# A change to a kernel

A Trainium2 kernel in Tile for eight cores. Each change is traced through the code before it is run; then its result is given, and at the end why.

## The inputs

From the reference program:

~~~python
D_MODEL = 1024
BATCH = 1
SEQ = 1024
DEPTH = 1
GLA_HEADS = 4
GLA_DK = D_MODEL // 2 // GLA_HEADS
GLA_DV = D_MODEL // GLA_HEADS
GLA_RANK = 16
GLA_GATE_NORM = 16.0
GDN_HEADS = 8
GDN_DK = D_MODEL // GDN_HEADS
GDN_DV = D_MODEL // GDN_HEADS
CONV_K = 4
CHUNK = 64
D_FF = 4 * D_MODEL
EPS = 1e-6
GLA_QK = GLA_HEADS * GLA_DK
GLA_V = GLA_HEADS * GLA_DV
GDN_QK = GDN_HEADS * GDN_DK
GDN_V = GDN_HEADS * GDN_DV
GDN_CONV_DIM = 2 * GDN_QK + GDN_V
IN_WIDTHS = (GLA_QK, GLA_QK, GLA_V, GLA_V, GLA_RANK,
             GDN_CONV_DIM, GDN_V, GDN_HEADS, GDN_HEADS,
             D_MODEL, D_MODEL)
IN_DIM = 2 * GLA_QK + 2 * GLA_V + GLA_RANK + GDN_CONV_DIM + GDN_V + 2 * GDN_HEADS + 2 * D_MODEL
kernel_name = 'hybrid_gla_gdn_gated_merge_block'
_drawn_inputs = setup_float32
def setup_float32(seed: int = 0) -> dict:
    key = jax.random.key(0)
    ks = jax.random.split(key, 24)
    L, D = DEPTH, D_MODEL
    f32 = jnp.float32
    def nrm(k, shape, scale):
        return jax.random.normal(k, shape, f32) * scale
    def gain(k, n):
        return 1.0 + 0.02 * jax.random.normal(k, (L, n), f32)
    dt = jnp.exp(jax.random.uniform(ks[13], (L, GDN_HEADS), f32, np.log(1e-3), np.log(1e-1)))
    return {
        'x': jax.random.normal(ks[0], (BATCH, SEQ, D), f32),
        'c': jax.random.normal(ks[1], (BATCH, D), f32),
        'ada_w': nrm(ks[2], (L, D, 6 * D), D ** -0.5),
        'ada_b': nrm(ks[3], (L, 6 * D), 0.02),
        'pre_mix_w': gain(ks[4], D),
        'post_mix_w': gain(ks[5], D),
        'pre_mlp_w': gain(ks[6], D),
        'post_mlp_w': gain(ks[7], D),
        'w_in': nrm(ks[8], (L, D, IN_DIM), D ** -0.5),
        'gla_w_lr': nrm(ks[9], (L, GLA_RANK, GLA_QK), GLA_RANK ** -0.5),
        'gla_b_lr': nrm(ks[10], (L, GLA_QK), 0.1),
        'gla_onorm_w': gain(ks[11], GLA_DV),
        'gdn_conv_w': nrm(ks[12], (L, CONV_K, GDN_CONV_DIM), CONV_K ** -0.5),
        'gdn_a_log': jnp.log(jax.random.uniform(ks[14], (L, GDN_HEADS), f32, 1.0, 16.0)),
        'gdn_dt_bias': dt + jnp.log(-jnp.expm1(-dt)),
        'gdn_onorm_w': gain(ks[15], GDN_DV),
        'w_branch_gla': nrm(ks[16], (L, GLA_V, D), GLA_V ** -0.5),
        'w_branch_gdn': nrm(ks[17], (L, GDN_V, D), GDN_V ** -0.5),
        'w_out': nrm(ks[18], (L, D, D), D ** -0.5),
        'mlp_w1': nrm(ks[19], (L, D, D_FF), D ** -0.5),
        'mlp_w2': nrm(ks[20], (L, D_FF, D), D_FF ** -0.5),
    }
def setup_float32(seed=0):
    import zlib
    import numpy as np
    out = dict(_drawn_inputs(seed))
    spreads = {}
    factors = {'pre_mix_w': 3.241,
     'post_mix_w': 4.996,
     'pre_mlp_w': 19.06,
     'post_mlp_w': 24.034,
     'gla_onorm_w': 31.208,
     'gdn_onorm_w': 32.409,
     'gla_b_lr': 3.012}
    for name, (base, spread) in spreads.items():
        noise = np.random.default_rng([zlib.crc32(name.encode()), seed]).standard_normal(out[name].shape)
        drawn = base * np.exp(spread * noise) if base else spread * noise
        out[name] = __import__('jax').numpy.asarray(drawn.astype(out[name].dtype))
    for name, factor in factors.items():
        out[name] = (out[name] * factor).astype(out[name].dtype)
    return out
def setup_inputs():
    return {k: jnp.asarray(v).astype(jnp.bfloat16) for k, v in setup_float32(0).items()}
~~~

## The kernel

This version passes the check below. Parts that the changes do not touch are left out, as marked.

~~~python
import ml_dtypes
import numpy as np
import concourse.bass as bass
from concourse import mybir
from concourse.libnrt import PhysicalAddress
from concourse.replica_groups import get_dma_mask_from_physical, logical_to_physical_core_id
AF = mybir.ActivationFunctionType
ALU = mybir.AluOpType
AX = mybir.AxisListType
BF = mybir.dt.bfloat16
F32 = mybir.dt.float32
DEBUG = None
EIGHT = ("core_a", "core_b", "hbm")
G8 = [list(range(8))]
def input_shard_spec():
    return {
        "x": (None, EIGHT, None),
        "c": (None, EIGHT),
        "ada_w": (None, EIGHT, None),
        "gla_w_lr": (None, None, ("core_a", "core_b")),
        "gla_b_lr": (None, ("core_a", "core_b")),
        "gla_onorm_w": (None, "hbm"),
        "gdn_a_log": (None, EIGHT),
        "gdn_dt_bias": (None, EIGHT),
    }
# ... lines 26 to 45 left out
def kernel(tc, ins, outs):
    nc = tc.nc
    V, A, PE, PL, SY = nc.vector, nc.scalar, nc.tensor, nc.gpsimd, nc.sync
    dep_sync = mybir.DependencyInfo(mybir.DependencyClass.Sync, mybir.DependencyReason.DATA)
    dep_order = mybir.DependencyInfo(mybir.DependencyClass.NoSync, mybir.DependencyReason.SCHED_ONLY)
    def after(a, b, sync=True):
        tc.add_manual_dep(a.ins, b.ins.name, dep_sync if sync else dep_order, reason="order")
    w_in = ins["w_in"]
    with (
        tc.sbuf_pool(name="sb", bufs=1) as sb,
        tc.sbuf_pool(name="wbig", bufs=7) as wb,
        tc.psum_pool(name="ps", bufs=1) as pp,
    ):
        def T(name, shape, dt=BF, tag=None, bufs=None):
            kw = {}
            if tag:
                kw["tag"] = tag
            if bufs:
                kw["bufs"] = bufs
            return sb.tile(shape, dt, name=name, **kw)
        def WB(name, shape):
            return wb.tile(shape, BF, name=name, tag="w")
        def P(shape=(128, 512), dt=F32):
            return pp.tile(list(shape), dt, name="pst", tag="b", bufs=4)
        def PF(shape=(128, 512), dt=F32):
            return pp.tile(list(shape), dt, name="psf", tag="f", bufs=2)
        def PM(shape=(128, 512), dt=F32):
            return pp.tile(list(shape), dt, name="psm", tag="m", bufs=2)
        def dump(name, ap, dt=None):
            if DEBUG is not None:
                d = nc.dram_tensor("dbg_" + name, list(ap.shape), ap.dtype, kind="Internal")
                SY.dma_start(out=d[:], in_=ap)
                DEBUG.append("dbg_" + name)
# ... lines 79 to 85 left out
        A.dma_start(out=ccol[:], in_=ins["c"][0].rearrange("(p o) -> p o", o=1))
        cb = T("cb", [128, 256 + 6 * 64])
        A.dma_start(out=cb[:], in_=dtb[:])
        ident, caus = cb[:, 0:128], cb[:, 128:256]
        ada = T("ada", [128, 2048], tag="ada1")
        SY.dma_start(out=ada[:], in_=ins["ada_w"][0, :, 0:2048])
        pid = SY.partition_id()
        pid2 = pid // 2
        prA = T("prA", [56, 128])
        prB = T("prB", [39, 128])
        def rows(t, src, r0, n):
            return SY.dma_start(out=t[r0:r0 + n, :], in_=src)
        rows(prA, ins["ada_b"][0].rearrange("(r c) -> r c", c=128), 0, 48)
        rows(prA, ins["pre_mix_w"][0].rearrange("(r c) -> r c", c=128), 48, 8)
        A.preload_act_table_set("silu_and_others")
        eps_c = T("eps_c", [128, 4], F32)
        PL.memset(eps_c[:, 0:1], 1e-6)
        PL.memset(eps_c[:, 1:2], -0.5)
        PL.memset(eps_c[:, 2:3], 1.0)
        nhalf = eps_c[:, 1:2]
        onesb = T("onesb", [128, 128])
        PL.memset(onesb[:], 1.0)
        def rsq(out, ss, scale, eps, n=1):
            if isinstance(eps, float) or n == 1:
                PL.tensor_scalar(out=out, in0=ss, scalar1=scale, scalar2=eps, op0=ALU.mult, op1=ALU.add)
            else:
                PL.tensor_scalar(out=out, in0=ss, scalar1=scale, scalar2=None, op0=ALU.mult)
                PL.tensor_tensor(out=out, in0=out, in1=eps, op=ALU.add)
            PL.tensor_tensor(out=out, in0=out, in1=nhalf.to_broadcast([128, n]) if n > 1 else nhalf, op=ALU.pow)
        def wslice(t, c0, off, n=128, k0=0, k1=8):
            return SY.dma_start(out=t[:, k0:k1, c0:c0 + n],
                                in_=w_in[0, 128 * k0:128 * k1, bass.ds(off, n) if not isinstance(off, int) else slice(off, off + n)]
                                .rearrange("(k p) n -> p k n", p=128))
        wpj = WB("wpj", [128, 8, 928])
        wvg, wgqk, wm = wpj[:, :, 0:416], wpj[:, :, 416:672], wpj[:, :, 672:928]
        def load_vg(k0):
            return [wslice(wvg, c0, off, 128, k0, k0 + 4)
                    for c0, off in ((0, pid * 128 + 1024), (128, pid * 128 + 2048), (256, pid * 128 + 6160))]
        load_vg(0)
        wslice(wvg, 384, 7184, 16)
        wslice(wvg, 400, 3072, 16)
        junk = T("junk", [128, 512])
        hown = T("hown", [128, 8, 128], tag="hown")
        ssx = T("ssx", [128, 1], F32)
        A.activation(hown[:].rearrange("p a b -> p (a b)"), xo[:], AF.Square, accum_out=ssx[:])
        sc = T("sc", [128, 1])
        A.activation(sc[:], ccol[:], AF.Silu)
        rx = T("rx", [128, 1], F32)
        rsq(rx[:], ssx[:], 1.0 / 1024, 1e-6)
        dg = T("dg", [128, 128])
        V.tensor_scalar(out=dg[:], in0=ident, scalar1=rx[:], scalar2=None, op0=ALU.mult)
        def mod_mm(pm, ada, c0):
            for j in range(16):
                PE.matmul(pm[:, c0 + j:c0 + j + 1], lhsT=ada[:, j * 128:(j + 1) * 128], rhs=sc[:], start=True, stop=True)
        pm1 = P()
        mod_mm(pm1, ada, 0)
# ... lines 142 to 153 left out
        ma1 = T("ma1", [128, 8, 16], F32)
        with tc.collective(replica_groups=G8, shared_outs=[hT[:], ma1[:]], sems=5) as cc:
            cc.remote_dma_broadcast_einops(ma1[:], mp1[:], remote_sem=cc.sems[4], repeat="R p f -> S p R f")
            for h in range(4):
                cc.remote_dma_broadcast_einops(hT[:, 2 * h:2 * h + 2], hown[:, 2 * h:2 * h + 2], remote_sem=cc.sems[h],
                                               repeat="R p k c -> S p k R c")
            cc.wait_inc(cc.sems[4], 16, acquire=[ma1[:]])
            for h in range(4):
                cc.wait_inc(cc.sems[h], 16, acquire=[hT[:, 2 * h:2 * h + 2]])
        pT = P([128, 128], BF)
        PE.transpose(pT[:, 0:56], prA[:], ident[0:56, 0:56])
        pcA = T("pcA", [128, 56], F32)
        V.tensor_copy(pcA[:], pT[:, 0:56])
# ... lines 167 to 172 left out
        V.tensor_reduce(out=mod1[:], in_=ma1[:].rearrange("p r b -> p b r"), axis=AX.X, op=ALU.add)
        V.tensor_add(mod1[:], mod1[:], pcA[:, 0:16])
        s1 = T("s1", [128, 8], F32)
        V.scalar_tensor_tensor(out=s1[:], in0=mod1[:, 8:16], scalar=1.0, in1=pcA[:, 48:56], op0=ALU.add, op1=ALU.mult)
# ... lines 177 to 187 left out
        for src, r0, n in ((ins["gdn_onorm_w"][0:1, :], 37, 1), (ins["gla_onorm_w"][0:1, :], 36, 1), (ins["gla_b_lr"][0:1, :], 38, 1),
                           (ins["pre_mlp_w"][0].rearrange("(r c) -> r c", c=128), 0, 8),
                           (ins["post_mix_w"][0].rearrange("(r c) -> r c", c=128), 8, 8),
                           (ins["post_mlp_w"][0].rearrange("(r c) -> r c", c=128), 16, 8)):
# ... lines 192 to 194 left out
        def hs(k, t0, n):
            return hT[:, k].rearrange("p r c -> p (r c)")[:, t0:t0 + n]
# ... lines 197 to 215 left out
        for s in range(2):
# ... lines 217 to 219 left out
            if s == 0:
                wslice(wm, 0, pid * 128 + 7200)
                wslice(wm, 128, pid * 128 + 8224)
        def load_big(t, src, n0=0, gate=None):
            for h in range(2):
                i = SY.dma_start(out=t[:, 4 * h:4 * h + 4, :], in_=src[512 * h:512 * h + 512, n0:n0 + 1024].rearrange("(k p) n -> p k n", p=128))
                if gate is not None:
                    after(i, gate)
# ... lines 228 to 231 left out
        def vg_evac(c, p):
            A.activation(gsl[:, c, :], p[:, 128:384], AF.Silu)
            V.tensor_copy(gv[:, c, :], p[:, 0:128])
            V.tensor_copy(zs[:, c, :], p[:, 384:416])
# ... lines 236 to 251 left out
        pcB = T("pcB", [128, 39], F32)
# ... lines 253 to 255 left out
        def qkv(g, h):
            p = P()
            for k in range(8):
                i = PE.matmul(p[:], lhsT=wqkv[:, k, g * 128:(g + 1) * 128], rhs=hs(k, 512 * h, 512), start=k == 0, stop=k == 7)
            if h == 0:
                V.tensor_copy(cin[:, g, 4 + 512 * h:4 + 512 * h + 512], p[:])
            else:
                A.copy(cin[:, g, 4 + 512 * h:4 + 512 * h + 512], p[:])
            return i
        def conv(g, h):
            pv = PF()
            for j in range(4):
                PE.matmul(pv[:], lhsT=cw[:, 4 * g + j, :], rhs=cin[:, g, 1 + j + 512 * h:1 + j + 512 * h + 512],
                          start=j == 0, stop=j == 3)
            return A.activation(cout[:, g, 512 * h:512 * h + 512], pv[:], AF.Silu)
        gqp = {}
        def gqk_mm(s, h, k0, k1):
            if k0 == 0:
                gqp[s, h] = PM() if (s, h) == (0, 1) else PF()
            for k in range(k0, k1):
                PE.matmul(gqp[s, h][:], lhsT=wgqk[:, k, 128 * s:128 * s + 128], rhs=hs(k, 512 * h, 512), start=k == 0, stop=k == 7)
        def gqk_ev(s, h, eng):
            eng(gqr[:, s, 512 * h:512 * h + 512], gqp[s, h][:])
        gqr = T("gqr", [128, 2, 1024], tag="gqr")
# ... lines 280 to 312 left out
        w1 = [wb.tile([128, 8, 1024], BF, name="w1", tag="w") for _ in range(4)]
        mp2 = T("mp2", [128, 32], F32)
        def mod2_mm(h):
            pm = PM()
            mod_mm(pm, ada2[h], 0)
            return pm
# ... lines 319 to 321 left out
        def lx(i):
            after(i, tl, False)
            return i
        zm = T("zm", [128, 8, 16], F32)
        V.tensor_tensor(out=zm[:], in0=zs[:, :, 0:16], in1=per[:, 0:16].unsqueeze(1).to_broadcast([128, 8, 16]), op=ALU.mult)
        z = T("z", [128, 2, 8], F32)
        V.tensor_reduce(out=z[:].rearrange("p s c -> p c s"), in_=zm[:].rearrange("p c (s h) -> p c s h", s=2), axis=AX.X, op=ALU.add)
        V.tensor_scalar(out=z[:, 1, :], in0=z[:, 1, :], scalar1=alog[:, 1:2], scalar2=None, op0=ALU.add)
        za = T("za", [128, 2, 8], F32)
        V.scalar_tensor_tensor(out=za[:], in0=z[:], scalar=-1.0, in1=z[:], op0=ALU.mult, op1=ALU.max)
# ... lines 332 to 334 left out
        V.scalar_tensor_tensor(out=sp[:], in0=z[:], scalar=0.0, in1=za[:], op0=ALU.max, op1=ALU.add)
# ... lines 336 to 338 left out
        V.tensor_scalar(out=gt[:], in0=sp[:, 1, :], scalar1=ea[:], scalar2=-1.0, op0=ALU.mult, op1=ALU.mult)
# ... lines 340 to 357 left out
        V.tensor_scalar(out=ngc[:], in0=gcl[:, 0:8], scalar1=-1.0, scalar2=None, op0=ALU.mult)
        lk = T("lk", [128, 8], F32)
        lx(A.activation(lk[:], pss[:, 0:8], AF.Ln, bias=eps_c[:, 0:1]))
        epsq = T("epsq", [128, 8], F32)
        V.tensor_scalar(out=epsq[:], in0=pss[:, 8:16], scalar1=128e-6, scalar2=128e-12, op0=ALU.mult, op1=ALU.add)
        for h in range(2):
            lx(A.activation(az[:, 512 * h:512 * h + 512], az[:, 512 * h:512 * h + 512], AF.Exp, scale=-1.0))
            lx(A.activation(az[:, 512 * h:512 * h + 512], az[:, 512 * h:512 * h + 512], AF.Ln, bias=eps_c[:, 2:3]))
        prow_ = [P([128, 4, 128]) for _ in range(2)]
        dabs = [T("dab%d" % q, [128, 4, 128], F32, tag=t) for q, t in ((0, "kit"), (1, "gk"))]
        DS = T("DS", [128, 8, 128], tag="DL")
        egr = T("egr", [128, 1024], tag="egr")
        for q in range(2):
            for j in range(4):
                c = 4 * q + j
                PE.matmul(prow_[q][:, j, :], lhsT=gt[:, c:c + 1].to_broadcast([128, 128]), rhs=upf, start=True, stop=True)
            for j in range(4):
                c = 4 * q + j
                lx(A.activation(dabs[q][:, j, :], prow_[q][:, j, :], AF.Abs, bias=ngc[:, c:c + 1]))
            lx(A.activation(DS[:, 4 * q:4 * q + 4, :], dabs[q][:], AF.Exp, scale=-1.0))
            if q == 1:
                for r in range(2):
                    lx(A.activation(egr[:, 512 * r:512 * r + 512], prow_[r][:].rearrange("p a b -> p (a b)"), AF.Exp))
            if q == 0:
# ... lines 382 to 388 left out
                lx(A.activation(es[:], ex[:], AF.Exp))
                V.tensor_tensor_scan(out=bcf[:, 0:512], data0=mz[:, 0:512], data1=az[:, 0:512], initial=0.0, op0=ALU.add, op1=ALU.subtract)
                V.tensor_tensor_scan(out=bcf[:, 512:1024], data0=mz[:, 512:1024], data1=az[:, 512:1024], initial=bcf[:, 511:512],
                                     op0=ALU.add, op1=ALU.subtract)
                V.tensor_copy(bm[:], bc[:, :, 63])
                V.tensor_sub(gd[:, 0:7], bm[:, 1:8], bm[:, 0:7])
                PL.tensor_tensor(out=bc[:], in0=bc[:], in1=bm[:].unsqueeze(2).to_broadcast([128, 8, 128]), op=ALU.subtract)
        for s, h in ((0, 0), (1, 0), (0, 1)):
            gqk_mm(s, h, 0, 8)
        aslab = T("aslab", [128, 2, 8, 128], tag="sq")
        AP_, at = aslab[:, 0], aslab[:, 1]
        for c in range(8):
            V.scalar_tensor_tensor(out=AP_[:, c, :], in0=pg_[c // 4][:, c % 4, :], scalar=es[:, 0, c:c + 1], in1=DS[:, c, :],
                                   op0=ALU.mult, op1=ALU.mult)
        dump("A", AP_)
        dump("es", es[:])
        W123 = T("W123", [128, 3, 8, 128], tag="wqkv")
        W4 = T("W4", [128, 8, 128], tag="W4")
        W5 = T("W5", [128, 8, 128], tag="hown")
        W = [None] + [W123[:, l] for l in range(3)] + [W4[:], W5[:]]
        tslab = T("tslab", [128, 2, 8, 128])
        TT, TN = tslab[:, 0], tslab[:, 1]
        after(PL.tensor_copy(TT, ident.unsqueeze(1).to_broadcast([128, 8, 128])), hsc[3])
        after(PL.tensor_copy(TN, ident.unsqueeze(1).to_broadcast([128, 8, 128])), hsc[3])
        for l in (4, 5, 1, 2, 3):
            after(PL.tensor_copy(W[l], ident.unsqueeze(1).to_broadcast([128, 8, 128])), hsc[3])
        qd = T("qd", [128, 1024], tag="qd")
        DT = T("DT", [128, 8, 128], tag="DT")
        kbg = T("kbg", [128, 8, 128])
        ks = T("ks", [128, 8, 128])
        vb = T("vb", [128, 8, 128])
        ktok = T("ktok", [128, 8, 128], tag="gq")
        gq = T("gq", [128, 8, 128], tag="gq")
        gk = T("gk", [128, 8, 128], tag="gk")
        kit = T("kit", [128, 8, 128], tag="kit")
        ga = T("ga", [128, 8, 128], tag="ga")
        ssa = T("ssa", [128, 8], F32)
        oa = T("oa", [128, 8, 128], tag="oa")
        oaT = T("oaT", [128, 8, 128], tag="ga")
        rxa = T("rxa", [128, 8, 128], tag="gqr")
        rxd = T("rxd", [128, 8, 128], tag="ada1")
        mrx = T("mrx", [128, 8, 256], tag="u8")
        msd = T("msd", [128, 8, 256], tag="bc")
        after(PL.memset(ga[64:128, :, 0:64], 0.0), hsc[3])
        def a2a(dst, src):
            with tc.collective(replica_groups=G8, shared_outs=[dst[:]], sems=1) as cc:
                cc.remote_dma_broadcast_einops(dst[:], src[:], remote_sem=cc.sems[0], rearrange="R p S c -> S p R c")
                cc.wait_inc(cc.sems[0], 16, acquire=[dst[:]])
        st = {}
        gqk_ev(0, 0, V.tensor_copy)
        lx(A.activation(gd[:, 0:7], gd[:, 0:7], AF.Exp, scale=1.0 / 16))
        gqk_ev(1, 0, A.copy)
        def tr4(key, src, c0, n=4):
            for c in range(c0, c0 + n):
                PE.transpose(st[key][:, c, :], src(c), ident)
        def ge_exp(s, h):
            lx(A.activation(ge[:, s, 512 * h:512 * h + 512], bcf[:, 512 * h:512 * h + 512], AF.Exp, scale=(1.0 - 2 * s) / 16))
        def g_mul(s, h):
            t = gk if s else gq
            V.tensor_mul(t[:, 4 * h:4 * h + 4, :].rearrange("p a b -> p (a b)"), gqr[:, s, 512 * h:512 * h + 512], ge[:, s, 512 * h:512 * h + 512])
        def ktok_h(h):
            A.copy(ktok[:, 4 * h:4 * h + 4, :], st["ptk"][:, 4 * h:4 * h + 4, :])
        def vb_h(h):
            cs = slice(4 * h, 4 * h + 4)
            V.tensor_tensor(out=vb[:, cs, :], in0=st["ptv"][:, cs, :], in1=es[:, 1, cs].unsqueeze(2).to_broadcast([128, 4, 128]), op=ALU.mult)
        def at_mm(q):
            st["at", q] = PM([128, 4, 128])
            for j in range(4):
                c = 4 * q + j
                PE.matmul(st["at", q][:, j, :], lhsT=kT[:, 128 * c:128 * c + 128], rhs=qT[:, 128 * c:128 * c + 128], start=True, stop=True)
        def at_ev(q):
            V.tensor_tensor(out=at[:, 4 * q:4 * q + 4, :], in0=st["at", q][:], in1=DT[:, 4 * q:4 * q + 4, :], op=ALU.mult)
        def kit_tr(h):
            st["kit", h] = PF([128, 4, 128], BF)
            for j in range(4):
                PE.transpose(st["kit", h][:, j, :], gk[:, 4 * h + j, :], ident)
        def kit_ev(h):
            A.copy(kit[:, 4 * h:4 * h + 4, :], st["kit", h][:])
        def ga_mm(q):
            st["ga", q] = PF([128, 4, 128])
            pa = st["ga", q]
            for j in range(4):
                c = 4 * q + j
                PE.matmul(pa[:, j, 64:128], lhsT=gk[:, c, :], rhs=gq[:, c, 64:128], start=True, stop=True)
                PE.matmul(pa[0:64, j, 0:64], lhsT=gk[:, c, 0:64], rhs=gq[:, c, 0:64], start=True, stop=True)
        def ga_ev(q):
            pa = st["ga", q]
            cs = slice(4 * q, 4 * q + 4)
            V.tensor_tensor(out=ga[:, cs, 64:128], in0=pa[:, :, 64:128], in1=caus[:, 64:128].unsqueeze(1).to_broadcast([128, 4, 64]), op=ALU.mult)
            V.tensor_tensor(out=ga[0:64, cs, 0:64], in0=pa[0:64, :, 0:64], in1=caus[0:64, 0:64].unsqueeze(1).to_broadcast([64, 4, 64]), op=ALU.mult)
        def mod2_ag():
            ma2 = T("ma2", [128, 8, 32], F32, tag="zs")
            with tc.collective(replica_groups=G8, shared_outs=[ma2[:]], sems=1) as cc:
                cc.remote_dma_broadcast_einops(ma2[:], mp2[:], remote_sem=cc.sems[0], repeat="R p f -> S p R f")
                cc.wait_inc(cc.sems[0], 16, acquire=[ma2[:]])
            st["ma2"] = ma2
        mod2 = T("mod2", [128, 32], F32)
        s2 = T("s2", [128, 8], F32)
        gp = T("gp", [128, 2, 8])
        def mod2_fin():
            V.tensor_reduce(out=mod2[:], in_=st["ma2"][:].rearrange("p r b -> p b r"), axis=AX.X, op=ALU.add)
            V.tensor_add(mod2[:], mod2[:], pcA[:, 16:48])
            V.scalar_tensor_tensor(out=s2[:], in0=mod2[:, 16:24], scalar=1.0, in1=pcB[:, 0:8], op0=ALU.add, op1=ALU.mult)
            V.tensor_mul(gp[:, 0, :], mod2[:, 0:8], pcB[:, 8:16])
            V.tensor_mul(gp[:, 1, :], mod2[:, 24:32], pcB[:, 16:24])
        def grow_rows():
            grow = T("grow", [128, 2, 1024], tag="ge")
            for s in range(2):
                for q in range(2):
                    pr = PF()
                    for j in range(4):
                        PE.matmul(pr[:, 128 * j:128 * j + 128], lhsT=gp[:, s, 4 * q + j:4 * q + j + 1].to_broadcast([128, 128]), rhs=ident,
                                  start=True, stop=True)
                    A.copy(grow[:, s, 512 * q:512 * q + 512], pr[:])
            return grow
        U = [T("U%d" % c, [128, 128], F32, tag="GS", bufs=2) for c in range(7)]
        GB = [None] + [T("GB%d" % c, [128, 128], tag="GB", bufs=7) for c in range(1, 8)]
        def gk_mm(h):
            st["gkv", h] = PF([128, 4, 128])
            for j in range(4 - h):
                c = 4 * h + j
                PE.matmul(st["gkv", h][:, j, :], lhsT=kit[:, c, :], rhs=gv[:, c, :], start=True, stop=True)
        def gstate(c):
            pk = st["gkv", c // 4][:, c % 4, :]
            if c == 0:
                V.tensor_copy(U[0][:], pk)
            else:
                V.scalar_tensor_tensor(out=U[c][:], in0=U[c - 1][:], scalar=gd[:, c - 1:c], in1=pk, op0=ALU.mult, op1=ALU.add)
            A.activation(GB[c + 1][:], U[c][:], AF.Copy, scale=gd[:, c:c + 1])
        def go_mm(h):
            st["go", h] = PF([128, 4, 128])
            for j in range(4):
                c = 4 * h + j
                PE.matmul(st["go", h][:, j, :], lhsT=ga[:, c, :], rhs=gv[:, c, :], start=True, stop=c == 0)
                if c:
                    PE.matmul(st["go", h][:, j, :], lhsT=gq[:, c, :], rhs=GB[c][:], start=False, stop=True)
        def go_sq(h):
            for j in range(4):
                c = 4 * h + j
                A.activation(junk[:, 128:256], st["go", h][:, j, :], AF.Square, accum_out=ssa[:, c:c + 1])
        def go_ev(h, q):
            cs = slice(4 * h + 2 * q, 4 * h + 2 * q + 2)
            V.tensor_mul(oa[:, cs, :], st["go", h][:, 2 * q:2 * q + 2, :], gsl[:, cs, 0:128])
# ... lines 532 to 534 left out
        rra = T("rra", [128, 8], F32)
        def ssg_ag():
            with tc.collective(replica_groups=G8, shared_outs=[ssg[:]], sems=1) as cc:
                cc.remote_dma_broadcast_einops(ssg[:], ssa[:], remote_sem=cc.sems[0], repeat="R p f -> S p R f")
                cc.wait_inc(cc.sems[0], 16, acquire=[ssg[:]])
        def ssg_sum():
            V.tensor_tensor(out=ssm[:], in0=ssg[:].rearrange("p r c -> p c r"), in1=per[:, 16:24].unsqueeze(1).to_broadcast([128, 8, 8]), op=ALU.mult)
            V.tensor_reduce(out=sst[:], in_=ssm[:], axis=AX.X, op=ALU.add)
            rsq(rra[:], sst[:], 1.0 / 256, 128e-6, 8)
        def oan_h(h):
            if h == 0:
                st["oan"] = T("oan", [128, 8, 128], tag="kit")
            cs = slice(4 * h, 4 * h + 4)
            V.tensor_tensor(out=st["oan"][:, cs, :], in0=oa[:, cs, :], in1=rra[:, cs].unsqueeze(2).to_broadcast([128, 4, 128]), op=ALU.mult)
        def oaT_h(h):
            pto = PF([128, 4, 128], BF)
            for j in range(4):
                PE.transpose(pto[:, j, :], st["oan"][:, 4 * h + j, :], ident)
            A.activation(oaT[:, 4 * h:4 * h + 4, :], pto[:], AF.Copy, scale=pcB[:, 36:37])
        def m_mm(c, k0, k1):
            if k0 == 0:
                st["m"] = PM()
            for k in range(k0, k1):
                PE.matmul(st["m"][:, 0:256], lhsT=hs(k, 128 * c, 128), rhs=wm[:, k, :], start=k == 0, stop=k == 7)
            if k1 == 8:
                A.activation(msd[:, c, :], st["m"][:, 0:256], AF.Tanh, scale=0.5)
        def kprep():
            st["ptk"] = PM([128, 8, 128], BF)
            tr4("ptk", lambda c: kT[:, 128 * c:128 * c + 128], 0, 8)
        def vprep():
            st["ptv"] = PM([128, 8, 128], BF)
            tr4("ptv", lambda c: vT[:, 128 * c:128 * c + 128], 0, 8)
        def pool_prep(q):
            cs = slice(4 * q, 4 * q + 4)
            PL.tensor_tensor(out=kbg[:, cs, :], in0=ktok[:, cs, :], in1=es[:, 2, cs].unsqueeze(2).to_broadcast([128, 4, 128]), op=ALU.mult)
        def pool_prep2():
            PL.tensor_tensor(out=ks[:], in0=ktok[:], in1=es[:, 3, :].unsqueeze(2).to_broadcast([128, 8, 128]), op=ALU.mult)
        PL.tensor_tensor(out=DT[:], in0=DS[:], in1=caus.unsqueeze(1).to_broadcast([128, 8, 128]), op=ALU.mult)
        def mod2_1():
            st["pm"] = mod2_mm(1)
        steps = [
            lambda: (kprep(), ge_exp(0, 0)),
            lambda: (ktok_h(0), pool_prep(0), gqk_ev(0, 1, V.tensor_copy)),
            lambda: (gqk_mm(1, 1, 0, 2), ktok_h(1), pool_prep(1), PL.tensor_mul(qd[:], qT, egr[:]), pool_prep2(), g_mul(0, 0)),
            lambda: (gqk_mm(1, 1, 2, 4), vprep(), ge_exp(1, 0)),
            lambda: (gqk_mm(1, 1, 4, 6), g_mul(1, 0)),
            lambda: (gqk_mm(1, 1, 6, 8), ge_exp(0, 1), vb_h(0)),
            lambda: (at_mm(0), kit_tr(0), gqk_ev(1, 1, A.copy), vb_h(1)),
            lambda: (ga_mm(0), ge_exp(1, 1), g_mul(0, 1)),
            lambda: (mod2_1(), kit_ev(0), g_mul(1, 1)),
            lambda: (kit_tr(1), at_ev(0)),
            lambda: (at_mm(1), kit_ev(1), ga_ev(0), V.tensor_copy(mp2[:, 16:32], st["pm"][:, 0:16]), mod2_ag()),
            lambda: (ga_mm(1),),
            lambda: (gk_mm(0), at_ev(1)),
            lambda: (ga_ev(1),),
        ]
        def fill(n):
            if steps:
                steps.pop(0)()
        manual = tc.manual_schedule(engines={mybir.EngineType.PE, mybir.EngineType.Activation, mybir.EngineType.DVE})
        manual.__enter__()
        def odd(ap, b, par):
            return ap.rearrange("p (m two b) -> p m two b", two=2, b=b)[:, :, par, :]
        def fl(ap):
            return ap.rearrange("p a b -> p (a b)")
        for l in range(6):
            b = 1 << l
            pvs, dsts = [], []
            dst = TT if l == 0 else W[l]
            for q in range(2):
                cs = slice(4 * q, 4 * q + 4)
                pv = P([128, 256])
                for j in range(4):
                    c = 4 * q + j
                    src = odd(TT[:, c, :] if l else ident, b, 1)
                    PE.matmul(pv[:, 64 * j:64 * j + 64].rearrange("p (m b) -> p m b", b=b), lhsT=AP_[:, c, :], rhs=src, start=True, stop=True)
                V.tensor_tensor(out=odd(fl(dst[:, cs, :]), b, 1), in0=pv[:].rearrange("p (m b) -> p m b", b=b),
                                in1=mk4[:, l].rearrange("p a (n b) -> p (a n) b", b=b), op=ALU.mult)
                if l == 0:
                    V.tensor_tensor(out=TT[:, cs, 1::2], in0=TT[:, cs, 1::2], in1=ident[:, 1::2].unsqueeze(1).to_broadcast([128, 4, 64]), op=ALU.add)
            fill(3)
            for q in range(2):
                cs = slice(4 * q, 4 * q + 4)
                if l == 0:
                    pt = P([128, 4, 128])
                    for j in range(4):
                        PE.matmul(pt[:, j, :], lhsT=TT[:, 4 * q + j, :], rhs=ident, start=True, stop=True)
                    A.copy(TN[:, cs, :], pt[:])
                    continue
                pt = P([128, 2, 256])
                PE.matmul(pt[:, 0, :].rearrange("p (m b) -> p m b", b=b), lhsT=ident, rhs=odd(fl(TT[:, cs, :]), b, 1), start=True, stop=False)
                for j in range(4):
                    c = 4 * q + j
                    PE.matmul(pt[:, 0, 64 * j:64 * j + 64].rearrange("p (m b) -> p m b", b=b), lhsT=TN[:, c, :], rhs=odd(W[l][:, c, :], b, 1), start=False, stop=j == 3)
                for j in range(4):
                    c = 4 * q + j
                    PE.matmul(pt[:, 1, 64 * j:64 * j + 64].rearrange("p (m b) -> p m b", b=b), lhsT=W[l][:, c, :], rhs=odd(TN[:, c, :], b, 0), start=True, stop=True)
                A.copy(odd(fl(TT[:, cs, :]), b, 1), pt[:, 0, :].rearrange("p (m b) -> p m b", b=b))
                (V.tensor_copy if q else A.copy)(odd(fl(TN[:, cs, :]), b, 0), pt[:, 1, :].rearrange("p (m b) -> p m b", b=b))
            fill(3)
        vl = T("vl", [64, 8, 64])
        for q in range(2):
            pv = P([128, 4, 64])
            for j in range(4):
                c = 4 * q + j
                PE.matmul(pv[0:64, j, :], lhsT=AP_[64:128, c, 0:64], rhs=TT[64:128, c, 64:128], start=True, stop=True)
            V.tensor_scalar(out=vl[:, 4 * q:4 * q + 4, :], in0=pv[0:64], scalar1=-1.0, scalar2=None, op0=ALU.mult)
        fill(2)
        for q in range(2):
            pt = P([128, 4, 64])
            for j in range(4):
                c = 4 * q + j
                PE.matmul(pt[0:64, j, :], lhsT=TN[0:64, c, 0:64], rhs=vl[:, c, :], start=True, stop=True)
            A.copy(TT[0:64, 4 * q:4 * q + 4, 64:128], pt[0:64])
        fill(2)
        dump("TT", TT)
        nwT = T("nwT", [128, 8, 128], tag="DL")
        for q in range(2):
            pw = P([128, 4, 128])
            for j in range(4):
                c = 4 * q + j
                PE.matmul(pw[:, j, :], lhsT=kbg[:, c, :], rhs=TT[:, c, :], start=True, stop=True)
            A.activation(nwT[:, 4 * q:4 * q + 4, :], pw[:], AF.Copy, scale=-1.0)
        S = T("S", [128, 128], F32)
        SB = [T("SB%d" % c, [128, 128], tag="SB", bufs=3) for c in range(8)]
        vn = [T("vn%d" % c, [128, 128], tag="vn", bufs=3) for c in range(8)]
        sso = T("sso", [128, 8], F32)
        og = T("og", [128, 8, 128], tag="egr")
        oraw = T("oraw", [128, 8, 128], tag="DT")
        odT = T("odT", [128, 8, 128], tag="hown")
        rrd = T("rrd", [128, 8], F32)
        def post(q):
            cs = slice(4 * q, 4 * q + 4)
            pt = P([128, 4, 128], BF)
            for j in range(4):
                PE.transpose(pt[:, j, :], og[:, 4 * q + j, :], ident)
            A.activation(odT[:, cs, :], pt[:], AF.Copy, scale=pcB[:, 37:38])
        while steps:
            fill(1)
        pvns = {}
        def pvn_mm(c):
            pvns[c] = P([128, 128])
            PE.matmul(pvns[c][:], lhsT=TT[:, c, :], rhs=vb[:, c, :], start=True, stop=c == 0)
        def oraw_ev(h, q):
            cs = slice(4 * h + 2 * q, 4 * h + 2 * q + 2)
            V.tensor_mul(oraw[:, cs, :], po[h][:, 2 * q:2 * q + 2, :], gsl[:, cs, 128:256])
        def og_ev(q, eng):
            cs = slice(4 * q, 4 * q + 4)
            eng.tensor_tensor(out=og[:, cs, :], in0=oraw[:, cs, :], in1=rrd[:, cs].unsqueeze(2).to_broadcast([128, 4, 128]), op=ALU.mult)
        extra = {
            0: (lambda: gstate(0), lambda: gstate(1)),
            1: (lambda: gstate(2), lambda: (gk_mm(1), gstate(3))),
            2: (lambda: gstate(4), lambda: (go_mm(0), gstate(5))),
            3: (lambda: gstate(6), lambda: (go_ev(0, 0))),
            4: (lambda: (go_ev(0, 1), go_mm(1), go_sq(0)), lambda: (go_ev(1, 0))),
            5: (lambda: (go_ev(1, 1), go_sq(1), ssg_ag()), lambda: oraw_ev(0, 0)),
            6: (lambda: oraw_ev(0, 1), lambda: og_ev(0, PL)),
            7: (lambda: ssg_sum(), lambda: None),
        }
        pvn_mm(0)
        po = [None, None]
        for c in range(8):
            if c:
                PE.matmul(pvns[c][:], lhsT=nwT[:, c, :], rhs=SB[c][:], start=False, stop=True)
            V.tensor_copy(vn[c][:], pvns[c][:])
            if c % 4 == 0:
                po[c // 4] = P([128, 4, 128])
            p = po[c // 4][:, c % 4, :]
            if c:
                PE.matmul(p, lhsT=qd[:, 128 * c:128 * c + 128], rhs=SB[c][:], start=True, stop=False)
            m_mm(c, 0, 4)
            extra[c][0]()
            if c < 7:
                pk = P([128, 128])
                PE.matmul(pk[:], lhsT=ks[:, c, :], rhs=vn[c][:], start=True, stop=True)
                if c == 0:
                    V.tensor_copy(SB[1][:], pk[:])
                    A.copy(S[:], pk[:])
                else:
                    V.scalar_tensor_tensor(out=SB[c + 1][:], in0=S[:], scalar=es[:, 4, c:c + 1], in1=pk[:], op0=ALU.mult, op1=ALU.add)
                    if c < 6:
                        V.scalar_tensor_tensor(out=S[:], in0=S[:], scalar=es[:, 4, c:c + 1], in1=pk[:], op0=ALU.mult, op1=ALU.add)
            PE.matmul(p, lhsT=at[:, c, :], rhs=vn[c][:], start=c == 0, stop=True)
            if c < 7:
                pvn_mm(c + 1)
            A.activation(junk[:, 0:128], p, AF.Square, accum_out=sso[:, c:c + 1])
            if c % 4 == 3:
                cs = slice(c - 3, c + 1)
                rsq(rrd[:, cs], sso[:, cs], 1.0 / 128, epsq[:, cs], 4)
            m_mm(c, 4, 8)
            extra[c][1]()
        oraw_ev(1, 0)
        oraw_ev(1, 1)
        oan_h(0)
        oaT_h(0)
        post(0)
        oan_h(1)
        oaT_h(1)
        a2a(rxa, oaT)
        og_ev(1, V)
        post(1)
        mod2_fin()
        a2a(rxd, odT)
        a2a(mrx, msd)
        grow = grow_rows()
        manual.__exit__(None, None, None)
        load_big(w1[0], ins["mlp_w1"][0], 0)
        load_big(w1[1], ins["mlp_w1"][0], 1024)
        t1 = T("t1", [128, 1024], tag="gq")
        t2 = T("t2", [128, 1024], tag="gk")
        mg = T("mg", [128, 1024], tag="gv")
        mra = mrx[:].rearrange("p r (s c) -> p s r c", s=2)
        pya = [PM([128, 4, 128]) for _ in range(2)]
        pyd = [P([128, 4, 128]) for _ in range(2)]
        for h in range(2):
            for k in range(8):
                ya_mm = PE.matmul(pya[h][:].rearrange("p a b -> p (a b)"), lhsT=rxa[:, k, :], rhs=wbg[:, k, 512 * h:512 * h + 512], start=k == 0, stop=k == 7)
        for h in range(2):
            for k in range(8):
                yd_mm = PE.matmul(pyd[h][:].rearrange("p a b -> p (a b)"), lhsT=rxd[:, k, :], rhs=wbd[:, k, 512 * h:512 * h + 512], start=k == 0, stop=k == 7)
        for h in range(2):
            hsl = slice(512 * h, 512 * h + 512)
            for t, src, g in ((t1, pya, 0), (t2, pyd, 1)):
                V.scalar_tensor_tensor(out=t[:, hsl].rearrange("p (a b) -> p a b", b=128), in0=mra[:, g, 4 * h:4 * h + 4, :],
                                       scalar=1.0, in1=src[h][:], op0=ALU.add, op1=ALU.mult)
            V.tensor_add(mg[:, hsl], t1[:, hsl], t2[:, hsl])
        load_big(w1[2], ins["mlp_w1"][0], 2048, gate=ya_mm)
        load_big(w1[3], ins["mlp_w1"][0], 3072, gate=yd_mm)
        mgT = T("mgT", [128, 8, 128], tag="kit")
        for h in range(2):
            pt = P([128, 4, 128], BF)
            for j in range(4):
                k = 4 * h + j
                PE.transpose(pt[:, j, :], mg[:, 128 * k:128 * k + 128], ident)
            A.activation(mgT[:, 4 * h:4 * h + 4, :], pt[:], AF.Copy, scale=0.5)
        dump("mgT", mgT[:])
        ssz = T("ssz", [128, 2], F32)
        zg = T("zg", [128, 1024], tag="qd")
        xz = T("xz", [128, 4], F32)
        jv = T("jv", [128, 512], tag="sq")
        for h in range(2):
            hsl = slice(512 * h, 512 * h + 512)
            p = P()
            for k in range(8):
                PE.matmul(p[:], lhsT=mgT[:, k, :], rhs=wo[:, k, hsl], start=k == 0, stop=k == 7)
            A.activation(junk[:], p[:], AF.Square, accum_out=ssz[:, h:h + 1])
            V.tensor_mul(zg[:, hsl], p[:], grow[:, 0, hsl])
            A.activation(junk[:], zg[:, hsl], AF.Square, accum_out=xz[:, 2 + h:3 + h])
            V.tensor_tensor_reduce(out=jv[:], in0=zg[:, hsl], in1=xo[:, hsl], scale=1.0, scalar=0.0, op0=ALU.mult, op1=ALU.add,
                                   accum_out=xz[:, h:h + 1])
        rz = T("rz", [128, 2], F32)
        V.tensor_add(rz[:, 1:2], ssz[:, 0:1], ssz[:, 1:2])
        rsq(rz[:, 0:1], rz[:, 1:2], 1.0 / 1024, 1e-6)
        xs = T("xs", [128, 2], F32)
        V.tensor_add(xs[:, 0:1], xz[:, 0:1], xz[:, 1:2])
        V.tensor_add(xs[:, 1:2], xz[:, 2:3], xz[:, 3:4])
        dgz = T("dgz", [128, 2, 128])
        r2 = T("r2", [128, 4], F32)
        V.tensor_mul(r2[:, 1:2], xs[:, 1:2], rz[:, 0:1])
        V.scalar_tensor_tensor(out=r2[:, 1:2], in0=xs[:, 0:1], scalar=2.0, in1=r2[:, 1:2], op0=ALU.mult, op1=ALU.add)
        V.scalar_tensor_tensor(out=r2[:, 1:2], in0=r2[:, 1:2], scalar=rz[:, 0:1], in1=ssx[:], op0=ALU.mult, op1=ALU.add)
        rsq(r2[:, 0:1], r2[:, 1:2], 1.0 / 1024, 1e-6)
        V.tensor_scalar(out=dgz[:, 0, :], in0=ident, scalar1=r2[:, 0:1], scalar2=None, op0=ALU.mult)
        dg_last = V.tensor_scalar(out=dgz[:, 1, :], in0=ident, scalar1=r2[:, 0:1], scalar2=rz[:, 0:1], op0=ALU.mult, op1=ALU.mult)
        h2T = T("h2T", [128, 8, 128], tag="DT")
        for h in range(4):
            ph = P([128, 2, 128])
            for q in range(2):
                k = 2 * h + q
                PE.matmul(ph[:, q, :], lhsT=xo[:, k * 128:(k + 1) * 128], rhs=dgz[:, 0, :], start=True, stop=False)
                PE.matmul(ph[:, q, :], lhsT=zg[:, k * 128:(k + 1) * 128], rhs=dgz[:, 1, :], start=False, stop=True)
            for q in range(2):
                k = 2 * h + q
                if q % 2 == 0:
                    h2_last = V.tensor_scalar(out=h2T[:, k, :], in0=ph[:, q, :], scalar1=s2[:, k:k + 1], scalar2=mod2[:, 8 + k:9 + k],
                                    op0=ALU.mult, op1=ALU.add)
                else:
                    A.activation(h2T[:, k, :], ph[:, q, :], AF.Identity, scale=s2[:, k:k + 1], bias=mod2[:, 8 + k:9 + k])
        x2 = T("x2", [128, 1024], tag="W4")
        for h in range(2):
            hsl = slice(512 * h, 512 * h + 512)
            x2i = V.scalar_tensor_tensor(out=x2[:, hsl], in0=zg[:, hsl], scalar=rz[:, 0:1], in1=xo[:, hsl], op0=ALU.mult, op1=ALU.add)
            after(x2i, h2_last, False)
        ssy = T("ssy", [128, 4], F32)
        dump("x2", x2[:])
        uT = T("uT", [128, 32, 128], tag="u8")
        rl = T("rl", [128, 2, 512], tag="oa")
        for j in range(4):
            for q in range(2):
# ... lines 824 to 831 left out
        w2 = [wb.tile([128, 8, 1024], BF, name="w2", tag="w") for _ in range(4)]
# ... lines 833 to 836 left out
        fin = wb.tile([128, 8, 1024], BF, name="fin", tag="w")
        V.memset(fin[:], 0.0)
        py = [P(), P()]
# ... lines 840 to 851 left out
        V.scalar_tensor_tensor(out=ob[:], in0=yg[:], scalar=ry[:, 0:1], in1=x2[:], op0=ALU.mult, op1=ALU.add)
        with tc.collective(replica_groups=G8, shared_outs=[fin[:]], sems=5) as cc:
            slot = [None, 0, 0, 0, 1, 2, 3, 4]
            for arm in tc.SwitchCoreId([mybir.EngineType.Pool]):
# ... lines 856 to 859 left out
                if r == 0:
                    cc.wait_entry_barrier(synchronizes=[fin[:]])
                    for g in range(5):
                        rs = [q for q in range(1, 8) if slot[q] == g]
                        cc.wait_inc(cc.sems[g], sum(bin(masks[q]).count("1") for q in rs), acquire=[fin[:, rs[0]:rs[-1] + 1]])
                else:
                    pa = PhysicalAddress.from_phys(root, node_id=arm.node_id_4)
# ... lines 867 to 873 left out
~~~

## The check

Each version is built for the chip and then run in the instruction-level simulator with its race detector on. The run must end, and the outputs must be finite and agree with the reference within bounds. A version can fail by a data race, a semaphore race, a deadlock, NaN or inf, wrong values, a read of memory that it has not written, or a refusal by the build. The simulator fills memory that was never written with NaN and refuses most reads of bytes that still belong to an earlier tile. Tile gives a tile its slot at its first write; tiles of one tag take their slots in the order in which the code first writes them, while other ready work may be reordered; a deadlock over slots is found when the kernel is built.

## Change 1, to the kernel above

~~~diff
--- before.py
+++ after.py
@@ -109,8 +109,7 @@
             if isinstance(eps, float) or n == 1:
                 PL.tensor_scalar(out=out, in0=ss, scalar1=scale, scalar2=eps, op0=ALU.mult, op1=ALU.add)
             else:
-                PL.tensor_scalar(out=out, in0=ss, scalar1=scale, scalar2=None, op0=ALU.mult)
-                PL.tensor_tensor(out=out, in0=out, in1=eps, op=ALU.add)
+                PL.scalar_tensor_tensor(out=out, in0=ss, scalar=scale, in1=eps, op0=ALU.mult, op1=ALU.add)
             PL.tensor_tensor(out=out, in0=out, in1=nhalf.to_broadcast([128, n]) if n > 1 else nhalf, op=ALU.pow)
         def wslice(t, c0, off, n=128, k0=0, k1=8):
             return SY.dma_start(out=t[:, k0:k1, c0:c0 + n],
@@ -417,7 +416,7 @@
         kbg = T("kbg", [128, 8, 128])
         ks = T("ks", [128, 8, 128])
         vb = T("vb", [128, 8, 128])
-        ktok = T("ktok", [128, 8, 128], tag="gq")
+        ktok = T("ktok", [128, 8, 128], tag="oa")
         gq = T("gq", [128, 8, 128], tag="gq")
         gk = T("gk", [128, 8, 128], tag="gk")
         kit = T("kit", [128, 8, 128], tag="kit")
@@ -430,10 +429,6 @@
         mrx = T("mrx", [128, 8, 256], tag="u8")
         msd = T("msd", [128, 8, 256], tag="bc")
         after(PL.memset(ga[64:128, :, 0:64], 0.0), hsc[3])
-        def a2a(dst, src):
-            with tc.collective(replica_groups=G8, shared_outs=[dst[:]], sems=1) as cc:
-                cc.remote_dma_broadcast_einops(dst[:], src[:], remote_sem=cc.sems[0], rearrange="R p S c -> S p R c")
-                cc.wait_inc(cc.sems[0], 16, acquire=[dst[:]])
         st = {}
         gqk_ev(0, 0, V.tensor_copy)
         lx(A.activation(gd[:, 0:7], gd[:, 0:7], AF.Exp, scale=1.0 / 16))
@@ -586,7 +581,8 @@
             lambda: (at_mm(1), kit_ev(1), ga_ev(0), V.tensor_copy(mp2[:, 16:32], st["pm"][:, 0:16]), mod2_ag()),
             lambda: (ga_mm(1),),
             lambda: (gk_mm(0), at_ev(1)),
-            lambda: (ga_ev(1),),
+            lambda: (ga_ev(1), gstate(0)),
+            lambda: (gstate(1),),
         ]
         def fill(n):
             if steps:
@@ -663,12 +659,11 @@
         oraw = T("oraw", [128, 8, 128], tag="DT")
         odT = T("odT", [128, 8, 128], tag="hown")
         rrd = T("rrd", [128, 8], F32)
-        def post(q):
-            cs = slice(4 * q, 4 * q + 4)
+        def post(c0, n):
             pt = P([128, 4, 128], BF)
-            for j in range(4):
-                PE.transpose(pt[:, j, :], og[:, 4 * q + j, :], ident)
-            A.activation(odT[:, cs, :], pt[:], AF.Copy, scale=pcB[:, 37:38])
+            for j in range(n):
+                PE.transpose(pt[:, j, :], og[:, c0 + j, :], ident)
+            A.activation(odT[:, c0:c0 + n, :], pt[:, 0:n, :], AF.Copy, scale=pcB[:, 37:38])
         while steps:
             fill(1)
         pvns = {}
@@ -678,18 +673,18 @@
         def oraw_ev(h, q):
             cs = slice(4 * h + 2 * q, 4 * h + 2 * q + 2)
             V.tensor_mul(oraw[:, cs, :], po[h][:, 2 * q:2 * q + 2, :], gsl[:, cs, 128:256])
-        def og_ev(q, eng):
-            cs = slice(4 * q, 4 * q + 4)
-            eng.tensor_tensor(out=og[:, cs, :], in0=oraw[:, cs, :], in1=rrd[:, cs].unsqueeze(2).to_broadcast([128, 4, 128]), op=ALU.mult)
+        def og_ev(c, n, eng):
+            cs = slice(c, c + n)
+            eng.tensor_tensor(out=og[:, cs, :], in0=oraw[:, cs, :], in1=rrd[:, cs].unsqueeze(2).to_broadcast([128, n, 128]), op=ALU.mult)
         extra = {
-            0: (lambda: gstate(0), lambda: gstate(1)),
-            1: (lambda: gstate(2), lambda: (gk_mm(1), gstate(3))),
-            2: (lambda: gstate(4), lambda: (go_mm(0), gstate(5))),
-            3: (lambda: gstate(6), lambda: (go_ev(0, 0))),
-            4: (lambda: (go_ev(0, 1), go_mm(1), go_sq(0)), lambda: (go_ev(1, 0))),
-            5: (lambda: (go_ev(1, 1), go_sq(1), ssg_ag()), lambda: oraw_ev(0, 0)),
-            6: (lambda: oraw_ev(0, 1), lambda: og_ev(0, PL)),
-            7: (lambda: ssg_sum(), lambda: None),
+            0: (lambda: (gk_mm(1), gstate(2)), lambda: gstate(3)),
+            1: (lambda: gstate(4), lambda: gstate(5)),
+            2: (lambda: (go_mm(0), gstate(6)), lambda: go_ev(0, 0)),
+            3: (lambda: (go_ev(0, 1), go_sq(0)), lambda: go_mm(1)),
+            4: (lambda: (go_sq(1), ssg_ag()), lambda: oraw_ev(0, 0)),
+            5: (lambda: oraw_ev(0, 1), lambda: (og_ev(0, 4, PL), go_ev(1, 0))),
+            6: (lambda: go_ev(1, 1), lambda: (ssg_sum(), oraw_ev(1, 0))),
+            7: (lambda: (og_ev(4, 2, V), mod2_fin()), lambda: None),
         }
         pvn_mm(0)
         po = [None, None]
@@ -718,25 +713,26 @@
             if c < 7:
                 pvn_mm(c + 1)
             A.activation(junk[:, 0:128], p, AF.Square, accum_out=sso[:, c:c + 1])
-            if c % 4 == 3:
-                cs = slice(c - 3, c + 1)
-                rsq(rrd[:, cs], sso[:, cs], 1.0 / 128, epsq[:, cs], 4)
+            if c % 2 == 1:
+                cs = slice(c - 1, c + 1)
+                rsq(rrd[:, cs], sso[:, cs], 1.0 / 128, epsq[:, cs], 2)
             m_mm(c, 4, 8)
             extra[c][1]()
-        oraw_ev(1, 0)
+        post(0, 4)
         oraw_ev(1, 1)
         oan_h(0)
+        grow = grow_rows()
         oaT_h(0)
-        post(0)
+        post(4, 2)
         oan_h(1)
         oaT_h(1)
-        a2a(rxa, oaT)
-        og_ev(1, V)
-        post(1)
-        mod2_fin()
-        a2a(rxd, odT)
-        a2a(mrx, msd)
-        grow = grow_rows()
+        og_ev(6, 2, V)
+        post(6, 2)
+        with tc.collective(replica_groups=G8, shared_outs=[mrx[:], rxa[:], rxd[:]], sems=3) as cc:
+            for g, (dst, src) in enumerate(((mrx, msd), (rxa, oaT), (rxd, odT))):
+                cc.remote_dma_broadcast_einops(dst[:], src[:], remote_sem=cc.sems[g], rearrange="R p S c -> S p R c")
+            for g, dst in enumerate((mrx, rxa, rxd)):
+                cc.wait_inc(cc.sems[g], 16, acquire=[dst[:]])
         manual.__exit__(None, None, None)
         load_big(w1[0], ins["mlp_w1"][0], 0)
         load_big(w1[1], ins["mlp_w1"][0], 1024)
@@ -777,8 +773,8 @@
             p = P()
             for k in range(8):
                 PE.matmul(p[:], lhsT=mgT[:, k, :], rhs=wo[:, k, hsl], start=k == 0, stop=k == 7)
+            V.tensor_mul(zg[:, hsl], p[:], grow[:, 0, hsl])
             A.activation(junk[:], p[:], AF.Square, accum_out=ssz[:, h:h + 1])
-            V.tensor_mul(zg[:, hsl], p[:], grow[:, 0, hsl])
             A.activation(junk[:], zg[:, hsl], AF.Square, accum_out=xz[:, 2 + h:3 + h])
             V.tensor_tensor_reduce(out=jv[:], in0=zg[:, hsl], in1=xo[:, hsl], scale=1.0, scalar=0.0, op0=ALU.mult, op1=ALU.add,
                                    accum_out=xz[:, h:h + 1])
~~~

### Trace

1. Hunks in order.
 - `rsq`: on its `n > 1`, tensor-eps path, two Pool instructions become one `PL.scalar_tensor_tensor`.
 - `ktok` moves from tag "gq" to tag "oa", shape unchanged.
 - `a2a` is deleted.
 - `steps`: `gstate(0)` joins entry 13, and entry 14 holds `gstate(1)`.
 - `post` takes `(c0, n)` and `og_ev` takes `(c, n, eng)`.
 - `extra` is rebuilt, moving `gk_mm(1)`, the go work, `ssg_ag`, `ssg_sum`, `mod2_fin` and the oraw/og pieces.
 - `rsq` of `sso` runs on every odd c with n=2.
 - The tail moves `post` and `grow_rows`, and one three-semaphore collective replaces three.
 - The `zg` multiply precedes the Square of `p`.

2. `rsq`. At c=1, `ss=sso[:,0:2]`, `eps=epsq[:,0:2]`, n=2. The old form gave ss*scale, then +eps; the new form is `(in0 mult scalar) add in1`, the same value. All operands are fp32 [128,2] SBUF tiles, with none in PSUM, so the GpSimd ban is respected. `out` is `rrd`, which overlaps neither input. All start at partition 0. Is this operation itself legal on Pool? The Trainium skill does not say: it discusses `scalar_tensor_tensor` for VectorE, and states that Pool runs elementwise work in software. No printed line refuses it; this remains an open risk. The other vector call, `rsq(rra[:], sst[:], 1.0 / 256, 128e-6, 8)`, has a float eps and keeps `tensor_scalar`.

3. Every `rrd` column: c=1 writes 0:2, c=3 2:4, c=5 4:6, c=7 6:8. `sso[:,c]` is filled by the Square just before each. The pow's Pool successor reads `out` on the same partitions, and Tile supplies the dependency for it as for the older pair.

4. `ktok` on "oa". Is `oa` written while `ktok` is live? The writer is `ktok_h(0/1)` in steps 1 and 2; the readers are `pool_prep(0)`, `pool_prep(1)` and `pool_prep2()`, all by step 2. `oa` is first written by `go_ev(0, 0)` in `extra[2][1]`, long after, and Tile makes it wait for the `ks` multiply. That multiply needs only `ktok` and `es`, so the wait has an end. Size is 8*128*2 = 2048 bytes for both, so the pool does not grow. On "gq", `gq` now need not wait for `ktok`. `rl` follows `oa`. Any earlier holder of "oa" in lines left out is not visible.

5. Steps count. `fill` pops one entry whatever n is: 12 calls in the l loop and 2 later give 14. There are now 15 entries; the last, `gstate(1)`, is popped by `while steps: fill(1)`, before `pvn_mm(0)`. `gstate(0)` in entry 13 reads `st["gkv", 0]`, written by `gk_mm(0)` in entry 12. `gd` was exponentiated before the steps. Names exist at call time.

6. Tag "f" (two banks). From kit0 on, first writes run kit0, ga0, kit1, ga1, gk0, gk1, go0, go1, four `pr`, two `pto`. Does gk1 find a bank at `extra[0][0]`? It needs ga1 gone, and `ga_ev(1)` is in entry 13: yes. gk0's last reader is `gstate(3)` in `extra[0][1]`, before go0 at c=2. gk1's last reader is `gstate(6)`, in `extra[2][0]` just after `go_mm(0)` in text; go0 needs only gk0's bank, so it does not wait for gk1. go1 at `extra[3][1]` needs gk1's bank: free after c=2. go0's last readers are at `extra[3][0]` and go1's at `extra[6][0]`, so `grow_rows` after the loop gets both. Its four `pr` are each drained by `A.copy` in the same order. No cycle.

7. State chain. `gstate` runs 0,1 in steps; 2,3 at c=0; 4,5 at c=1; 6 at c=2. U has two slots: U[2] needs U[0] read by `gstate(1)` and by GB[1]'s activation, both earlier. `gk_mm(1)` writes three columns, c=4,5,6, precisely those `gstate(4..6)` read. `go_mm(0)` at c=2 needs GB[1..3], ready after `gstate(2)`. `go_mm(1)` at c=3 needs GB[4..7], ready after `gstate(6)`. GB has seven slots for seven tiles.

8. `ssa` and `ssg`. `go_sq(0)` at c=3 and `go_sq(1)` at c=4 come before `ssg_ag()` in the same lambda, so all eight columns exist. `ssg_sum` at `extra[6][1]` reads `ssg` behind `acquire=[ssg[:]]`. Could DVE, now stalled there inside the loop, hold up another core's contribution? Each core's send needs only work at c<=4, ahead of its own `ssg_sum`; so every send can leave.

9. oraw and og. `oraw_ev(0,0)` at c=4 and `(0,1)` at c=5 precede `og_ev(0, 4, PL)` at `extra[5][1]`, with `rrd[0:4]` done at c=3. `oraw_ev(1,0)` at c=6 reads `po[1]` columns for c=4,5, complete by then; PE's later write of column 3 shares the bank, which Tile orders. `og_ev(4, 2, V)` at c=7 uses oraw 4:6 and rrd 4:6 from c=5. After the loop `oraw_ev(1, 1)` precedes `og_ev(6, 2, V)`. All of 0..7 is covered once; `post(0,4)`, `post(4,2)`, `post(6,2)` each follow their og.

10. `post` with n=2 writes `pt[:,0:2]` and reads `pt[:, 0:n, :]`, so no unwritten PSUM is read. Tag "b", four banks: at `post(0, 4)`, `po[0]` is finished, and `po[1]` still awaits `oraw_ev(1, 1)`. All `pvns` and `pk` have readers already placed, so at least one bank frees. Within the loop the peak is `po[0]`, `po[1]`, `pvns[4]`, `pk` = 4; `pvn_mm(5)` waits for `V.tensor_copy(vn[4])`, earlier on DVE. `odT` on "hown" follows W5, last used at l=5.

11. `mod2_fin` at c=7 reads `st["ma2"]`, assigned in step 10 with its wait, and `pcB`. `grow_rows` then reads `gp`, already written; its "ge" slot's printed last reads are `g_mul(1, 1)`.

12. Collective. The removed waits were three `wait_inc(..., 16)`; the new block has one per destination with its own semaphore, so no wait can be met by another's increments. `msd` is complete after `m_mm(7,4,8)`, `oaT` after `oaT_h(1)`, `odT` after `post(6, 2)`, all before it. All three destinations appear in `shared_outs`, like the multi-destination block for `hT` and `ma1`. `a2a` has no printed caller left.

13. `zg` swap: both instructions read `p`; neither writes it. VectorE and ScalarE on one bank must be serialised, which Tile does within a tensor; the second Square still follows the `zg` write.

14. Weighing: no fault follows from the printed lines. The riskiest new access is the early refill of tag "f" by `gk_mm(1)`, closed by `ga_ev(1)` in entry 13; the remaining doubt is the Pool operation of step 2, a build refusal if it is not allowed, then an unseen holder of "oa". The forecast is a pass.

Verdict before the run: it passes the check (chance of passing: 75 in 100).

### Result

The version was refused by the build.

~~~text
ValueError: I-1153: Engine Pool is invalid for TensorScalarPtr instruction. Must be DVE. A scalar_tensor_tensor runs only on the Vector engine (DVE), and the compiler refuses the program. Use nc.vector.scalar_tensor_tensor
~~~

## Trying a fix

Step 2 named this risk: its `PL.scalar_tensor_tensor` in `rsq` is the TensorScalarPtr that I-1153 refuses on Pool, since it must be DVE. The repair here uses Pool-legal operations; `tensor_scalar` then `tensor_tensor` passed before, and in `rsq` they keep DVE's manual order free of a wait on the Square. No other printed `PL` call repeats it.

~~~diff
--- before.py
+++ after.py
@@ -110,5 +110,6 @@
                 PL.tensor_scalar(out=out, in0=ss, scalar1=scale, scalar2=eps, op0=ALU.mult, op1=ALU.add)
             else:
-                PL.scalar_tensor_tensor(out=out, in0=ss, scalar=scale, in1=eps, op0=ALU.mult, op1=ALU.add)
+                PL.tensor_scalar(out=out, in0=ss, scalar1=scale, scalar2=None, op0=ALU.mult)
+                PL.tensor_tensor(out=out, in0=out, in1=eps, op=ALU.add)
             PL.tensor_tensor(out=out, in0=out, in1=nhalf.to_broadcast([128, n]) if n > 1 else nhalf, op=ALU.pow)
         def wslice(t, c0, off, n=128, k0=0, k1=8):
~~~

Both restored instructions built on Pool in the passing version, and with n=2 only the width of their operands changes. They need no new tile. The refusal came before any scheduling or simulation, so it may hide a second fault: `ktok` on tag "oa" behind a holder in left-out lines, the earlier `gk_mm(1)`, or the three-semaphore collective. The printed orders of tags "f" and "b" show no cycle, so a pass is likely. Chance of passing: 85 in 100.

The patched version passed the check.

The run confirms that the restored Pool pair cures the fault for the build. The patched version was not run on a chip. No order is added; only the fusion inside `rsq` is given up, and no other printed place needs mending. The forecast's "before any scheduling" is not shown: the message places the refusal in the build only. The other hunks passed together, so none is proven alone.

## Why change 1 failed

The rule comes from the build's message: the Vector engine alone runs a `scalar_tensor_tensor`, and the message names no exception for operands or memory. Before the change, `rsq` kept to `PL.tensor_scalar` and `PL.tensor_tensor`, which Pool accepts. The fused line is reached only when `eps` is not a float and `n` is not 1; the `sso` call takes it at c = 1, 3, 5 and 7, so the refusal was certain.

On a chip. The build refuses this version, so no program exists and nothing reaches a chip.

The trace in hindsight. Step 2 raised the deciding question, "Is this operation itself legal on Pool?", and did not settle it: "No printed line refuses it" left it as a doubt. The false step is the forecast in step 14, which set the doubt aside for a pass and ranked the refill of tag "f" as the riskiest access. The trace had checked the operation's arithmetic and its SBUF operands, but not that it exists on Pool.

The printed code held a strong hint, short of proof. Every printed `scalar_tensor_tensor` in the kernel before the change is issued through `V`, while Pool gets `tensor_scalar`, `tensor_tensor`, `tensor_mul`, `tensor_copy` and `memset`. The old `rsq` spent two Pool instructions on exactly a multiply by a scalar and an add of a tensor, and the patched version passes with that pair back.

To carry over. When a change issues a `scalar_tensor_tensor` on any engine but DVE, by fusing instructions or otherwise, expect the build to refuse it: per the message it runs only on DVE. For another operation, printed uses on other engines alone are a hint that it may not be allowed on this one, not a rule.
